# A change to a kernel

A Trainium2 kernel in Tile. Each change is traced through the code before it is run; then its result is given, and at the end why.

## The inputs

From the reference program:

~~~python
D_MODEL = 1024
BATCH = 1
SEQ = 512
DEPTH = 1
CHUNK = 64
Q_BLOCK = 128
EPS = 1e-6
D_FF = 2816
A_HEADS = 8
A_HEAD_DIM = 64
A_Q_W = A_HEADS * A_HEAD_DIM
IDX_HEADS = 8
IDX_DIM = 64
TOPK_MAX = 256
B_HEADS = 8
QK_NOPE = 64
QK_ROPE = 32
V_DIM = 64
Q_LORA = 384
KV_LORA = 256
B_V_W = B_HEADS * V_DIM
ROPE_THETA = 10000.0
NUM_BUCKETS = 32
MAX_DISTANCE = 128
IN_SIZES = (A_Q_W, A_HEAD_DIM, A_HEAD_DIM, IDX_HEADS * IDX_DIM, IDX_DIM, IDX_HEADS,
            Q_LORA, KV_LORA, QK_ROPE, 2 * D_MODEL)
IN_COLS = sum(IN_SIZES)
N_ADA = 9
kernel_name = "hybrid_dsa_mla_macaron_block"
_drawn_inputs = setup_inputs
def setup_inputs(seed: int = 0) -> dict:
    key = jax.random.key(seed)
    ks = jax.random.split(key, 32)
    f32 = jnp.float32
    def nrm(k, shape, fan_in, mult=1.0):
        return jax.random.normal(k, shape, f32) * (mult * fan_in ** -0.5)
    def gain(k, shape):
        return 1.0 + 0.05 * jax.random.normal(k, shape, f32)
    x = jax.random.normal(ks[0], (BATCH, SEQ, D_MODEL), f32)
    c = jax.random.normal(ks[1], (BATCH, D_MODEL), f32)
    start = jax.random.randint(ks[2], (BATCH, 1), 0, 4096, dtype=jnp.int32)
    positions = start + jnp.arange(SEQ, dtype=jnp.int32)[None, :]
    L = DEPTH
    return {
        "x": x,
        "c": c,
        "positions": positions,
        "w_ada": nrm(ks[3], (L, D_MODEL, N_ADA * D_MODEL), D_MODEL, 0.5),
        "b_ada": 0.02 * jax.random.normal(ks[4], (L, N_ADA * D_MODEL), f32),
        "g_ffn1": gain(ks[5], (L, D_MODEL)),
        "w_ffn1_in": nrm(ks[6], (L, D_MODEL, 2 * D_FF), D_MODEL),
        "w_ffn1_down": nrm(ks[7], (L, D_FF, D_MODEL), D_FF),
        "g_mix": gain(ks[8], (L, D_MODEL)),
        "w_in": nrm(ks[9], (L, D_MODEL, IN_COLS), D_MODEL),
        "g_cq": gain(ks[10], (L, Q_LORA)),
        "w_uq": nrm(ks[11], (L, Q_LORA, B_HEADS * (QK_NOPE + QK_ROPE)), Q_LORA),
        "g_ckv": gain(ks[12], (L, KV_LORA)),
        "w_uk": nrm(ks[13], (L, KV_LORA, B_HEADS * QK_NOPE), KV_LORA),
        "w_uv": nrm(ks[14], (L, KV_LORA, B_HEADS * V_DIM), KV_LORA),
        "rel_bias": 0.5 * jax.random.normal(ks[15], (NUM_BUCKETS, A_HEADS), f32),
        "w_o_a": nrm(ks[16], (L, A_Q_W, D_MODEL), A_Q_W),
        "w_o_b": nrm(ks[17], (L, B_V_W, D_MODEL), B_V_W),
        "w_out": nrm(ks[18], (L, D_MODEL, D_MODEL), D_MODEL),
        "g_ffn2": gain(ks[19], (L, D_MODEL)),
        "w_ffn2_in": nrm(ks[20], (L, D_MODEL, 2 * D_FF), D_MODEL),
        "w_ffn2_down": nrm(ks[21], (L, D_FF, D_MODEL), D_FF),
        "g_final": gain(ks[22], (D_MODEL,)),
    }
def setup_inputs(seed=0):
    import zlib
    import numpy as np
    out = dict(_drawn_inputs(seed))
    spreads = {}
    factors = {'b_ada': 3.915,
     'g_ffn1': 6.529,
     'g_mix': 8.0,
     'g_cq': 8.0,
     'w_uq': 3.235,
     'g_ckv': 8.0,
     'w_uk': 3.659,
     'rel_bias': 4.91,
     'g_ffn2': 7.391}
    for name, (base, spread) in spreads.items():
        noise = np.random.default_rng([zlib.crc32(name.encode()), seed]).standard_normal(out[name].shape)
        drawn = base * np.exp(spread * noise) if base else spread * noise
        out[name] = __import__('jax').numpy.asarray(drawn.astype(out[name].dtype))
    for name, factor in factors.items():
        out[name] = (out[name] * factor).astype(out[name].dtype)
    return out
~~~

## The kernel

This version passes the check below. Parts that the changes do not touch are left out, as marked.

~~~python
import contextlib
import math
import numpy as np
import concourse.bass as bass
from concourse import mybir
from concourse.masks import make_identity
F32 = mybir.dt.float32
F32R = mybir.dt.float32r
BF16 = mybir.dt.bfloat16
I32 = mybir.dt.int32
AF = mybir.ActivationFunctionType
ALU = mybir.AluOpType
AX = mybir.AxisListType
P = 128
S = 512
D = 1024
KD = D // P
FF = 2816
NP_FF = FF // P
THIRDS = ((0, 8), (8, 15), (15, 22))
FIRST = 3
NH = 8
NEG = -1e30
EPS = 1e-6
TOPK = 128
LATER = 10 ** 6
ALL = slice(0, S)
HALVES = (slice(0, S // 2), slice(S // 2, S))
SPLIT = 3
URGENT = 2
EARLY = 2
POOL_K = range(1, KD)
POS_AT, T5_0, T5_N, ADA_N = 1, 8, 40, 41
SLOTS = {1: 74, 2: 13}
CAPS = {"x": 8, "h": 16, "hid": 20, "sg": 2, "mt0": 2, "mt256": 2, "nrm": 5, "wst": 3, "whi": 5, "wlo": 5, "ust": 2, "uhi": 2, "ulo": 2, "ada": 3, "junk": 1,
        "sc": 2, "t5m": 8, "t5o": 2, "t5i": 2, "t5d": 1, "t5w": 3, "thr": 2, "posf": 1, "ang": 2, "rope": 2,
        "qi": 8, "ki": 2, "ka": 2, "v": 2, "kr": 2, "qa": 8, "lat": 5, "cq": 10, "vb": 8, "score": 3, "mask": 3,
        "m8": 2, "widx": 1, "rl": 3, "gl": 2, "pair": 8, "pe": 4, "pA": 6, "pTA": 4, "bias": 3, "pB": 6, "pTB": 4,
        "oa": 8, "ob": 8, "gate": 4, "y": 16, "out": 4}
N_BANKS = 8
GATES = (8, 2, 2, 2, 2)
TINY = {"norm": 16, "sc": 1, "top": 4, "mla": 9, "dsa": 9}
BANK_CAPS = {"mm": 6, "rn": 2, "t5": 1, "ix": 2, "mg": 2, "uk": 2, "sa": 2, "sb": 2, "tpa": 1, "tpb": 1, "ava": 1, "avb": 1}
T5_BUCKETS = [15, 14, 13, 12, 11, 10, 9, 8, 7, 6, 5, 4, 3, 2, 1, 0,
              17, 18, 19, 20, 21, 22, 23, 24, 25, 26, 27, 28, 29, 30, 31]
T5_FROM = [-3.0e38, -90, -63, -45, -31, -22, -15, -11, -7, -6, -5, -4, -3, -2, -1, 0,
           1, 2, 3, 4, 5, 6, 7, 8, 12, 16, 23, 32, 46, 64, 91, 3.0e38]
V_BADA, V_G1, V_GM, V_G2, V_GF, V_GCQ, V_GCKV = 0, 72, 80, 88, 96, 104, 107
C_THR, C_FREQ, C_SGN, C_T5S, C_T5W, V_C, V_END = 109, 110, 111, 112, 113, 241, 257
def _mt(w):
    k, m = w.shape
    return w.reshape(k // P, P, m // P, P).transpose(2, 1, 0, 3)
def _prep(inp):
    a = {}
    f = lambda n: np.asarray(inp[n])[0]
    a["xT"] = f("x").T.reshape(KD, P, S)
    a["c"] = np.asarray(inp["c"])
    pos = np.asarray(inp["positions"]).astype(np.int32)
    a["posq"] = np.repeat(pos.reshape(P, 4).T, 32, axis=0)
    a["posk"] = pos.reshape(1, S)
    w = f("w_ada")
    a["w_ada"] = w.T.reshape(72, P, D)
    a["w_ada0"] = np.stack([_mt(w[:, j * P:(j + 1) * P])[0] for k in range(EARLY) for j in (KD + k, k)]).reshape(-1, P, D)
    col = lambda v: np.asarray(v).reshape(-1, P).T
    for n in (1, 2):
        w = _mt(f(f"w_ffn{n}_in"))
        first = np.stack([w[i + NP_FF * j] for i in range(FIRST) for j in (0, 1)])
        a[f"w{n}a"] = first.transpose(2, 1, 0, 3).reshape(KD, P, FIRST * 2 * P)
        a[f"w{n}b"] = np.stack([w[:NP_FF], w[NP_FF:]], axis=1)[FIRST:].reshape(-1, 2, P, KD * P)
        wd = f(f"w_ffn{n}_down").reshape(NP_FF, P, KD, P).transpose(2, 1, 0, 3)
        for t, (lo, hi) in enumerate(THIRDS):
            a[f"w{n}d{t}"] = wd[:, :, lo:hi].reshape(KD, P, (hi - lo) * P)
    w = f("w_in")
    o = np.cumsum([0, 512, 64, 64, 512, 64, 8, 384, 256, 32, 2048])
    qa, ka, va, qi, ki, wi, cq, ckv, kr, gt = (w[:, o[i]:o[i + 1]] for i in range(10))
    a["wia"] = np.concatenate([qi, ki, ka, va, kr, wi], axis=1).reshape(KD, P, 744)
    a["wib"] = _mt(np.concatenate([qa, cq, ckv, gt], axis=1)).reshape(-1, P, KD * P)
    uq = f("w_uq").reshape(384, NH, 96)
    nope = uq[:, :, :64].reshape(384, 512)
    pe = uq[:, :, 64:].reshape(384, 256)
    sw = np.concatenate([uq[:, :, 80:], uq[:, :, 64:80]], axis=2).reshape(384, 256)
    a["wuq"] = _mt(np.concatenate([nope, pe, sw], axis=1)).reshape(8, P, 384)
    a["wuk"] = _mt(f("w_uk")).reshape(4, P, 256)
    a["wuv"] = f("w_uv").reshape(2, P, 512).transpose(1, 0, 2).reshape(P, 1024)
    a["woa"] = _mt(f("w_o_a")).reshape(KD, P, 512)
    a["wob"] = _mt(f("w_o_b")).reshape(KD, P, 512)
    a["wout"] = _mt(f("w_out")).reshape(KD, P, D)
    rb = np.asarray(inp["rel_bias"])
    step = np.zeros((4, 4, 32, 4, NH), rb.dtype)
    for q in range(4):
        step[0, q, :31, q] = step[2, q, :31, q] = rb[T5_BUCKETS]
        step[1, q, 1:31, q] = step[3, q, 1:31, q] = rb[T5_BUCKETS[:-1]]
        step[3, q, 0, q] = rb[T5_BUCKETS[-1]]
    con = np.zeros((P, 4), np.float32)
    p = np.arange(P)
    con[:, 0] = np.array(T5_FROM, np.float32)[p % 32]
    freqs = np.float32(10000.0) ** (np.float32(-2) * np.arange(16, dtype=np.float32) / np.float32(32))
    con[:, 1] = freqs[p % 16]
    con[:, 2] = np.where(p % 32 < 16, -1.0, 1.0)
    con[:, 3] = np.where(p % 32 == 0, 1.0, -1.0)
    a["vecs"] = np.concatenate(
        [col(f("b_ada")), col(f("g_ffn1")), col(f("g_mix")), col(f("g_ffn2")),
         col(inp["g_final"]), col(f("g_cq")), col(f("g_ckv")), con,
         step.reshape(4, P, 32).transpose(1, 0, 2).reshape(P, P),
         np.repeat(col(np.asarray(inp["c"])[0]), 2, axis=1)], axis=1)
    return {k: np.ascontiguousarray(v) for k, v in a.items()}
UNIT = 512
BANK = 0
DSIZE = {F32: 4, F32R: 4, I32: 4, BF16: 2}
class View:
    def __init__(self, buf, chain, p, off, dims, dt):
        self.buf, self.chain, self.p, self.off, self.dims, self.dt = buf, chain, p, off, dims, dt
    def __getitem__(self, idx):
        idx = idx if isinstance(idx, tuple) else (idx,)
# ... lines 115 to 118 left out
        i0 = idx[0]
        if isinstance(i0, slice):
            a, b, _ = i0.indices(p[1] - p[0])
            p = (p[0] + a, p[0] + b)
        else:
            p = (p[0] + i0, p[0] + i0 + 1)
        for n, (st, size) in enumerate(self.dims):
            i = idx[n + 1] if n + 1 < len(idx) else slice(None)
            if isinstance(i, slice):
                a, b, c = i.indices(size)
                off += a * st
# ... lines 130 to 133 left out
    def rearrange(self, pat, **kw):
        dims = None
        if self.dims is not None and len(self.dims) == 1 and pat.startswith("p ("):
            (st, size), j = self.dims[0], next(iter(kw.values()))
            dims = [(st * (size // j), j), (st, size // j)]
        return View(self.buf, self.chain + [("rearrange", pat, kw)], self.p, self.off, dims, self.dt)
    def bitcast(self, dt):
        return View(self.buf, self.chain + [("bitcast", dt)], self.p, self.off, self.dims, dt)
    @property
    def n(self):
        return math.prod(s for _, s in self.dims)
    def box(self):
        if self.dims is None:
            return 0, 1 << 30, 0, 1 << 30
        return (*self.p, self.off, self.off + sum(st * (s - 1) for st, s in self.dims) + 1)
    def real(self):
        ap = self.buf.base()
        for kind, *a in self.chain:
            if kind == "get":
                ap = ap[a[0]]
            elif kind == "bitcast":
                ap = ap.bitcast(a[0])
            else:
                ap = ap.rearrange(a[0], **a[1])
        return ap
class Buf(View):
    def __init__(self, name, shape, dt, tag, fixed=None):
        dims, st = [], 1
        for d in reversed(shape[1:]):
            dims.insert(0, (st, d))
            st *= d
        super().__init__(self, [], (0, shape[0]), 0, dims, dt)
        self.name, self.shape, self.tag, self.fixed = name, shape, tag, fixed
        self.units = -(-st * DSIZE[dt] // (4 * UNIT)) if fixed is None else 0
        self.writes, self.reads, self.left, self.slot, self.where = [], [], 0, None, None
        self.freed, self.queued, self.group = 0.0, False, []
    def base(self):
        return self.slot if self.fixed is None else self.fixed
# ... lines 172 to 174 left out
def _overlap(a, b):
    return a[0] < b[1] and b[0] < a[1] and a[2] < b[3] and b[2] < a[3]
def _covers(a, b):
    return a[0] <= b[0] and a[1] >= b[1] and a[2] <= b[2] and a[3] >= b[3]
class Engine:
    def __init__(self, plan, name, nc_engine):
        self.plan, self.name, self.nc_engine = plan, name, nc_engine
    def __getattr__(self, fn):
        return lambda *a, **k: self.plan.record(self.name, self.nc_engine, fn, a, k)
class Plan:
    AHEAD, SHARE = 120.0, 0.7
    LAT = {"pe": 200.0, "act": 135.0, "dve": 130.0, "pool": 100.0, "dma": 910.0}
    LAT_TO = {("pe", "pe"): 0.0, ("act", "pe"): 165.0, ("dve", "pe"): 256.0, ("dve", "pool"): 155.0,
              ("act", "dma"): 70.0, ("dve", "dma"): 70.0, ("pe", "dma"): 70.0, ("dma", "pe"): 1000.0}
    def __init__(self, nc):
        self.ops, self.prio, self.wait, self.urgent = [], 0, None, ()
        self.tensor, self.scalar = Engine(self, "pe", nc.tensor), Engine(self, "act", nc.scalar)
        self.vector, self.gpsimd = Engine(self, "dve", nc.vector), Engine(self, "pool", nc.gpsimd)
        self.sync = Engine(self, "sp", nc.sync)
    @contextlib.contextmanager
    def after(self, op):
        self.wait = op
        yield
        self.wait = None
    def record(self, eng, nc_engine, fn, args, kw):
# ... lines 200 to 209 left out
        op.prio, self.prio, op.urgent = self.prio, self.prio + 1, self.urgent and eng in self.urgent
# ... lines 211 to 237 left out
        if eng == "pe":
            self.last_pe = op
        if self.wait and op.eng == "dma":
            deps[id(self.wait)] = self.wait
        op.bufs = list(bufs.values())
# ... lines 243 to 257 left out
        small = any(v.n == 1 and v.buf is not ins[0].buf for v in ins[1:])
# ... lines 259 to 270 left out
    def order(self):
# ... lines 272 to 288 left out
        while len(done) < len(self.ops):
# ... lines 290 to 335 left out
            for u in op.users:
                u.left -= 1
                lat = self.LAT_TO.get((e, u.eng), self.LAT[e])
                u.ready = max(u.ready, op.end + lat)
                if not u.left:
                    ready[u.eng].append(u)
        return sorted(done, key=lambda o: o.start)
    def slot_time(self, b, tags, head, live):
        if tags[b.tag][head[b.tag]] is not b:
            return 1e18
        if len(live[b.tag]) >= (CAPS.get(b.tag) or BANK_CAPS[b.tag]):
            return 1e18
        return min((t for c in self.classes(b) for t, i in self.free[c]), default=1e18)
    @staticmethod
    def classes(b):
        return (BANK,) if b.tag in BANK_CAPS else [c for c in SLOTS if c >= b.units]
    def take(self, b, live, s):
        for c in self.classes(b):
            now = [f for f in self.free[c] if f[0] <= s]
            if now:
                f = min(now)
                self.free[c].remove(f)
                b.where = (c, f[1])
                live[b.tag].append(b)
                return
    def give(self, b, live):
        self.free[b.where[0]].append((b.freed, b.where[1]))
        live[b.tag].remove(b)
    def issue(self, cp, pp):
        banks = [pp.tile([P, S], F32, name=f"bank{i}") for i in range(N_BANKS)]
        real = lambda v: v.real() if isinstance(v, View) else v
        for op in self.order():
            for b in op.allocs:
                if b.slot is None:
                    c, i = b.where
                    b.slot = banks[i] if c == BANK else cp.tile(list(b.shape), b.dt, name=b.name, tag=f"slot{c}_{i}", bufs=1)
            op.fn(*[real(v) for v in op.args], **{k: real(v) for k, v in op.kw.items()})
class Block:
    def __init__(self, tc, nc, A, out):
        self.tc, self.real_nc, self.A, self.out = tc, nc, A, out
        self.nc = Plan(nc)
    def g(self, name, dt=F32, shape=(P, S), tag=None):
        return Buf(name, tuple(shape), dt, tag)
    def small(self, kind, n=4):
        ring = self.tiny.setdefault(kind, [[], 0])
        if len(ring[0]) < TINY[kind]:
            name = f"tiny_{kind}{len(ring[0])}"
            ring[0].append(Buf(name, (P, 16), F32, None, self.cp.tile([P, 16], F32, name=name)))
        ring[1] += 1
        return ring[0][(ring[1] - 1) % TINY[kind]][:, 0:n]
    def bank(self, name, tag):
        return Buf(name, (P, S), F32, tag)
    @contextlib.contextmanager
    def later(self):
        self.nc.prio += LATER
        yield
        self.nc.prio -= LATER
    @contextlib.contextmanager
    def urgent(self, *engines):
        self.nc.urgent = engines or ("act", "dve", "pe")
        yield
        self.nc.urgent = ()
    def split(self, hi, lo, src):
        self.nc.scalar.copy(hi, src)
        self.nc.vector.tensor_tensor(lo, src, hi.bitcast(F32), op=ALU.subtract)
    def weights(self, src, name, n=D, tag="w"):
        w = D if tag == "w" else S
        st = self.g(f"ws_{name}", shape=(P, w), tag=tag + "st")
        hi = self.g(f"wh_{name}", F32R, shape=(P, w), tag=tag + "hi")
        lo = self.g(f"wl_{name}", F32R, shape=(P, w), tag=tag + "lo")
        self.nc.sync.dma_start(st[:, :n], src)
        self.split(hi[:, :n], lo[:, :n], st[:, :n])
        return hi, lo
    def mm3(self, ps, wh, wl, xh, xl, start, stop, hh=True):
        mm = self.nc.tensor.matmul
        if hh:
            mm(ps, wh, xh, start=start, stop=False)
        mm(ps, wh, xl, start=False, stop=False)
        mm(ps, wl, xh, start=False, stop=stop)
    def proj(self, w, x, nk, name, tag, cols=ALL):
        hi, lo = w
        ps = self.bank(name, tag)
        for k in range(nk):
            c = slice(k * P, (k + 1) * P)
            self.mm3(ps[:, cols], hi[:, c], lo[:, c], x[k][0][:, cols], x[k][1][:, cols], k == 0, k == nk - 1)
        return ps
    def squares(self, norm, t, cols=ALL):
        nc = self.nc
        n = norm["n"] = norm["n"] + 1
        if n == 1:
            norm["acc"] = self.g(f"acc_{norm['name']}", tag="nrm")
            nc.scalar.activation(norm["acc"], t, AF.Square)
            return
        sq = self.g(f"sq_{norm['name']}{n}", tag="nrm")
        nc.scalar.activation(sq[:, cols], t[:, cols], AF.Square)
        nc.vector.tensor_tensor(norm["acc"][:, cols], norm["acc"][:, cols], sq[:, cols], op=ALU.add)
    def rms(self, norm, cols=ALL):
        nc = self.nc
        name = f"{norm['name']}_{cols.start}"
        j0, j1 = cols.start // P, cols.stop // P
        ms = self.bank(f"ms_{name}", "rn")
        for j in range(j0, j1):
            nc.tensor.matmul(ms[:, 2 * j:2 * j + 2], norm["acc"][:, j * P:(j + 1) * P], self.ones_n[norm["dim"]],
                             start=True, stop=True)
        v, y, t = (self.small("norm", j1 - j0) for c in "vyt")
        h = self.small("norm", j1 - j0).bitcast(I32)
        V = nc.vector
        V.tensor_scalar(v, ms[:, 2 * j0:2 * j1:2], EPS, None, op0=ALU.add)
        V.tensor_scalar(h, v.bitcast(I32), 1, None, op0=ALU.logical_shift_right)
        V.tensor_scalar(y.bitcast(I32), h, -1, 0x5f3759df, op0=ALU.mult, op1=ALU.add)
        for _ in range(3):
            V.tensor_tensor(t, y, y, op=ALU.mult)
            V.scalar_tensor_tensor(t, t, -0.5, v, op0=ALU.mult, op1=ALU.mult)
            V.scalar_tensor_tensor(y, t, 1.5, y, op0=ALU.add, op1=ALU.mult)
        dg = self.g(f"dg_{name}", tag="nrm")
        for j in range(j0, j1):
            V.tensor_scalar(dg[:, j * P:(j + 1) * P], self.ident, y[:, j - j0:j - j0 + 1], None, op0=ALU.mult)
        r = self.bank(f"r_{name}", "rn")
        nc.tensor.matmul(r[:, cols], self.ones, dg[:, cols], start=True, stop=True)
        return r
    def norm(self, dim, name):
        return {"dim": dim, "name": name, "n": 0}
    def rms_of(self, tiles, dim, name):
        norm = self.norm(dim, name)
        for t in tiles:
            self.squares(norm, t)
        return self.rms(norm)
    def residual(self, name, tile, weights):
        norm = self.norm(D, name)
        for d in range(KD - SPLIT):
            tile(d, weights(d), ALL)
            self.squares(norm, self.x[d])
        w = [weights(d) for d in range(KD - SPLIT, KD)]
        r = []
        for cols in HALVES:
            for d in range(KD - SPLIT, KD):
                with self.urgent("act", "dve"):
                    tile(d, w[d - KD + SPLIT], cols)
                    self.squares(norm, self.x[d], cols)
            with self.urgent():
                r.append((cols, self.rms(norm, cols)))
        return r
    def modulated(self, h, x, r, a, sh, cols, pool):
        nc = self.nc
        hi, lo = (t[:, cols] for t in h)
        t = self.g(f"m{h[0].name}_{cols.start}", shape=(P, cols.stop - cols.start), tag=f"mt{cols.start}")
        nc.vector.scalar_tensor_tensor(t, x[:, cols], a, r[:, cols], op0=ALU.mult, op1=ALU.mult)
        nc.scalar.activation(hi, t, AF.Identity, bias=sh)
        if pool:
            nc.gpsimd.tensor_scalar(t, t, sh, None, op0=ALU.add)
            nc.gpsimd.tensor_tensor(lo, t, hi.bitcast(F32), op=ALU.subtract)
        else:
            nc.vector.scalar_tensor_tensor(lo, t, sh, hi.bitcast(F32), op0=ALU.add, op1=ALU.subtract)
    def first_group(self, name, site, r, src, n, widths, before=None):
        first = [self.bank(f"{name}_{m}", "mm") for m in range(len(widths))]
        h = []
        for k in range(KD):
            wh, wl = self.weights(src[k], f"{name}{k}", n)
            if before:
                before(k)
            a = self.a[:, site * 8 + k:site * 8 + k + 1]
            sh = self.mod[:, site * 24 + k:site * 24 + k + 1]
            h.append(tuple(self.g(f"{name}{c}{k}", F32R, tag="h") for c in "hl"))
            if k == 0 and len(r) > 1:
                self.nc.gpsimd.memset(h[0][0][:, HALVES[1]].bitcast(F32), 0.0)
            for cols, rr in r:
                with self.urgent() if k < URGENT else contextlib.nullcontext():
                    self.modulated(h[k], self.x[k], rr, a, sh, cols, site == 0 and k in POOL_K)
                for m, w in enumerate(widths):
                    c = slice(m * P, m * P + w)
                    start = k == 0 and cols.start == 0
                    if start:
                        self.nc.tensor.matmul(first[m][:w], wh[:, c], h[0][0], start=True, stop=False)
                    self.mm3(first[m][:w, cols], wh[:, c], wl[:, c], h[k][0][:, cols], h[k][1][:, cols],
                             False, k == KD - 1 and cols.stop == S, not start)
        return first, h
    def ada(self, j):
        w = self.g(f"ada{j}", shape=(P, D), tag="ada")
        self.nc.sync.dma_start(w, self.A["w_ada"][j])
        junk = self.g(f"junk{j}", BF16, shape=(P, D), tag="junk")
        self.nc.vector.tensor_tensor_reduce(
            out=junk, in0=w, in1=self.sc, scale=1.0, scalar=self.vecs[:, V_BADA + j:V_BADA + j + 1],
            op0=ALU.mult, op1=ALU.add, accum_out=self.mod[:, j:j + 1])
    def ada_early(self, i, j):
        nc = self.nc
        w = self.g(f"ada{j}", shape=(P, D), tag="ada")
        nc.sync.dma_start(w, self.A["w_ada0"][i])
        ps = self.bank(f"ada{j}p", "t5")
        for k in range(KD):
            nc.tensor.matmul(ps[:, 0:2], w[:, k * P:(k + 1) * P], self.scc[:, 2 * k:2 * k + 2], start=k == 0,
                             stop=k == KD - 1)
        nc.vector.tensor_tensor(self.mod[:, j:j + 1], ps[:, 0:1], self.vecs[:, V_BADA + j:V_BADA + j + 1], op=ALU.add)
    def gain(self, n, g0, k0, k1):
        self.nc.vector.scalar_tensor_tensor(
            self.a[:, n * 8 + k0:n * 8 + k1], self.mod[:, 24 * n + 8 + k0:24 * n + 8 + k1], 1.0,
            self.vecs[:, g0 + k0:g0 + k1], op0=ALU.add, op1=ALU.mult)
    def t5_setup(self):
        nc = self.nc
        V = nc.vector
        pi = self.g("posi", I32, shape=(P, P), tag="t5i")
        pk = self.g("posk", I32, shape=(1, S), tag="t5i")
        nc.sync.dma_start(pk, self.A["posk"])
        nc.sync.dma_start(pi, self.A["posq"])
        con = lambda c: self.vecs[:, c:c + 1]
        d = self.g("t5d", shape=(P, 64), tag="t5d")
        w = self.vecs[:, C_T5W:C_T5W + P]
        V.tensor_tensor(d[:, 0:32], w[:, 0:32], w[:, 32:64], op=ALU.subtract)
        V.scalar_tensor_tensor(d[:, 32:64], w[:, 96:128], con(C_T5S), w[:, 64:96], op0=ALU.mult, op1=ALU.add)
        V.tensor_scalar(d[:, 32:64], d[:, 32:64], 0.5, None, op0=ALU.mult)
        self.t5 = [self.g(f"t5w{i}", BF16, shape=(P, 64), tag="t5w") for i in range(3)]
        for i in range(3):
            V.tensor_copy(self.t5[i], d)
            if i < 2:
                V.tensor_tensor(d, d, self.t5[i], op=ALU.subtract)
        self.thr = self.g("thr", shape=(P, P), tag="thr")
        self.thn = self.g("thn", shape=(P, P), tag="thr")
        V.tensor_scalar(self.thr, pi, con(C_THR), None, op0=ALU.add)
        V.tensor_scalar(self.thn, self.thr, -1.0, 0.5, op0=ALU.mult, op1=ALU.add)
        self.posf = self.g("posf", tag="posf")
        V.tensor_copy(self.posf[0:1], pk)
        ps = self.bank("posp", "t5")
        nc.tensor.matmul(ps, self.ones[0:1, :], self.posf[0:1], start=True, stop=True)
        V.tensor_copy(self.posf, ps)
    def t5_rows(self, it):
        nc = self.nc
        b, n = it // 8, P * (it // 8 + 1)
        ms = [self.g(f"t5m{it}_{e}", BF16, shape=(P, 2, S), tag="t5m") for e in range(2)]
        for j in range(4):
            c = slice(4 * it + j, 4 * it + j + 1)
            m = ms[j % 2][:, j // 2, :n]
            if j % 2:
                nc.scalar.activation(m, self.posf[:, :n], AF.Sign, bias=self.thn[:, c])
            else:
                nc.vector.tensor_scalar(m, self.posf[:, :n], self.thr[:, c], None, op0=ALU.is_ge)
        ps = self.bank(f"t5p{it}", "t5")
        for i in range(3):
            for j in range(4):
                w = self.t5[i][:, 32 * (j % 2):32 * (j % 2) + 32]
                nc.tensor.matmul(ps[32 * j:32 * j + 32, :n], w, ms[j % 2][:, j // 2, :n], start=i == 0, stop=i == 2)
        o = self.g(f"t5o{it}", tag="t5o")
        nc.scalar.copy(o[:, :n], ps[:, :n])
        nc.sync.dma_start(self.bias_d[b][(it % 8) * P:(it % 8 + 1) * P, :], o[:, :n])
    def rope_tables(self):
        nc = self.nc
        V = nc.vector
        ang = self.g("ang", tag="ang")
        k = self.g("angk", tag="ang")
        V.tensor_scalar(ang, self.posf, self.vecs[:, C_FREQ:C_FREQ + 1], None, op0=ALU.mult)
        magic = float(1.5 * 2 ** 23)
        c1 = float(np.float32(6.28125))
        c2 = float(np.round((2 * math.pi - c1) * 2 ** 20) / 2 ** 20)
        c3 = float(np.float32(2 * math.pi - c1 - c2))
        for s in (1024.0, 1.0):
            V.tensor_scalar(k, ang, 1.0 / (2 * math.pi * s), magic, op0=ALU.mult, op1=ALU.add)
            V.tensor_scalar(k, k, -magic, None, op0=ALU.add)
            for c in (c1, c2, c3):
                V.scalar_tensor_tensor(ang, k, -c * s, ang, op0=ALU.mult, op1=ALU.add)
        V.tensor_scalar(ang, ang, 3.1415925, -3.1415925, op0=ALU.min, op1=ALU.max)
        self.sin, self.cos = self.g("sin", tag="rope"), self.g("cos", tag="rope")
        nc.scalar.activation(self.sin, ang, AF.Sin)
        nc.scalar.activation(k, ang, AF.Abs)
        V.tensor_scalar(k, k, -1.0, math.pi / 2, op0=ALU.mult, op1=ALU.add)
        nc.scalar.activation(self.cos, k, AF.Sin)
        V.tensor_scalar(self.sin, self.sin, self.vecs[:, C_SGN:C_SGN + 1], None, op0=ALU.mult)
    def swiglu(self, n, site, r, before_group=None, fill=None, after_group=None):
        nc, A = self.nc, self.A
        first, h = self.first_group(f"f{n}", site, r, A[f"w{n}a"], 2 * FIRST * P, [P] * (2 * FIRST), before_group)
        if after_group:
            after_group()
        hid = [None] * NP_FF
        def gated(i, pg, pu):
            sg = self.g(f"sg{n}_{i}", tag="sg")
            nc.scalar.activation(sg, pg, AF.Silu)
            nc.vector.tensor_tensor(sg, sg, pu, op=ALU.mult)
            hi, lo = self.g(f"hh{n}_{i}", F32R, tag="hid"), self.g(f"hl{n}_{i}", F32R, tag="hid")
            self.split(hi, lo, sg)
            hid[i] = (hi, lo)
        for i in range(FIRST):
            gated(i, first[2 * i], first[2 * i + 1])
        for t, (i0, i1) in enumerate(THIRDS):
            for i in range(max(i0, FIRST), i1):
                wg = self.weights(A[f"w{n}b"][i - FIRST, 0], f"{n}g{i}")
                pg = self.proj(wg, h, KD, f"pg{n}_{i}", "mm")
                wu = self.weights(A[f"w{n}b"][i - FIRST, 1], f"{n}u{i}")
                pu = self.proj(wu, h, KD, f"pu{n}_{i}", "mm")
                gated(i, pg, pu)
                if fill:
                    fill()
            def weights(d):
                return self.weights(A[f"w{n}d{t}"][d], f"{n}d{t}_{d}", (i1 - i0) * P)
            def tile(d, w, cols=ALL):
                ps = self.proj(w, hid[i0:i1], i1 - i0, f"pd{n}_{t}{d}_{cols.start}", "mm", cols)
                gt = self.gt[:, site * 8 + d:site * 8 + d + 1]
                x = self.x[d][:, cols]
                nc.vector.scalar_tensor_tensor(x, ps[:, cols], gt, x, op0=ALU.mult, op1=ALU.add)
                if fill and cols.start == 0:
                    fill()
            if t < 2:
                for d in range(KD):
                    tile(d, weights(d))
        return self.residual(f"n{n + n // 2}", tile, weights)
    def stacked(self, q, base, src, swap, scale=1.0):
        nc = self.nc
        rows = src[base:base + 64]
        h, l = (q[64:128], q[0:64]) if swap else (q[0:64], q[64:128])
        nc.scalar.mul(h, rows, scale)
        nc.vector.scalar_tensor_tensor(l, rows, scale, h.bitcast(F32), op0=ALU.mult, op1=ALU.subtract)
    def doubled(self, name, base, src, tag):
        nc = self.nc
        kh, kl = self.g(f"{name}h", F32R, tag=tag), self.g(f"{name}l", F32R, tag=tag)
        rows = src[base:base + 64]
        ob = 64 - base
        nc.scalar.copy(kh[base:base + 64], rows)
        nc.vector.tensor_copy(kh[ob:ob + 64], kh[base:base + 64].bitcast(F32))
        nc.vector.tensor_tensor(kl[base:base + 64], rows, kh[base:base + 64].bitcast(F32), op=ALU.subtract)
        nc.scalar.copy(kl[ob:ob + 64], kl[base:base + 64].bitcast(F32))
        return kh, kl
    def mixing(self, r):
        nc, A = self.nc, self.A
        V = nc.vector
        widths = [P] * 5 + [104]
        first, h = self.first_group("hm", 1, r, A["wia"], 744, widths)
# ... lines 658 to 685 left out
        R = slice(64, 96)
# ... lines 687 to 711 left out
        def in_tile(m, tag="mm"):
            return self.proj(self.weights(A["wib"][m], f"ib{m}"), h, KD, f"ib{m}", tag)
# ... lines 714 to 725 left out
        def gate(m):
            t = self.g(f"gl{m}", tag="gl")
            nc.scalar.copy(t, in_tile(9 + m, "mg"))
            state["gate"] = nc.sync.dma_start(self.gate_d[m], t)
        def top_k(b):
            n = P * (b + 1)
            sc = scores[b]
            for i in range(TOPK // 8):
                m8 = self.small("top", 8)
                V.max(m8, sc[:, :n])
                V.match_replace(out=sc[:, :n], in_to_replace=m8, in_values=sc[:, :n], imm_value=-3.0e38)
            mk = self.g(f"mask{b}", BF16, shape=(P, n), tag="mask")
            V.tensor_scalar(mk[:, :n], sc[:, :n], -2.0e38, NEG, op0=ALU.is_gt, op1=ALU.mult)
            masks.append(mk)
        def latent(tiles, n, gcol, name):
            r = self.rms_of(tiles, n, name)
            o = []
            for k, x in enumerate(tiles):
                V.scalar_tensor_tensor(x, x, self.vecs[:, gcol + k:gcol + k + 1], r, op0=ALU.mult, op1=ALU.mult)
                hi, lo = self.g(f"{name}h{k}", F32R, tag="cq"), self.g(f"{name}l{k}", F32R, tag="cq")
                self.split(hi, lo, x)
                o.append((hi, lo))
            return o
# ... lines 749 to 764 left out
        def uq(m):
            return self.proj(self.weights(A["wuq"][m], f"uq{m}", 384, "u"), cq, 3, f"uq{m}", "uk")
        def rotary(grp):
            pe, sw = uq(4 + grp), uq(6 + grp)
            t = self.g(f"pe{grp}", tag="rl")
            u = self.g(f"pu{grp}", tag="rl")
            V.tensor_tensor(t, pe, self.cos, op=ALU.mult)
            V.tensor_tensor(u, sw, self.sin, op=ALU.mult)
            V.tensor_tensor(t, t, u, op=ALU.add)
            hi, lo = self.g(f"peh{grp}", F32R, tag="pe"), self.g(f"pel{grp}", F32R, tag="pe")
            self.split(hi, lo, t)
            return hi, lo
# ... lines 777 to 797 left out
        def mla_scores(hd, qh, ql, kh, kl):
            K = slice(0, 96)
# ... lines 800 to 896 left out
        def mla_first(hd):
            if hd % 4 == 0:
                state["pe"] = rotary(hd // 4)
            if hd % 2 == 0:
                heads.extend(mla_pair(hd // 2, state["pe"]))
            return mla_scores(hd, *heads[hd])
        def dsa_next(item):
            if state["prev"]:
                dsa_values(*state["prev"])
            state["prev"] = (*item, dsa_scores(*item)) if item else None
# ... lines 907 to 940 left out
        for d in range(KD):
            self.x[d] = self.g(f"x2_{d}", tag="x")
        def tile(d, w, cols):
            ps = self.proj(w, y, KD, f"out{d}_{cols.start}", "mm", cols)
            x = self.x[d]
            if cols.start == 0:
                with nc.after(state["last"]):
                    nc.sync.dma_start(x, self.x_d[d])
            V.scalar_tensor_tensor(x[:, cols], ps[:, cols], self.gt[:, 8 + d:9 + d], x[:, cols],
                                   op0=ALU.mult, op1=ALU.add)
        return self.residual("n2", tile, lambda d: self.weights(A["wout"][d], f"out{d}"))
    def split_rows(self, hi, lo, ps, rows):
        self.nc.scalar.copy(hi[0:64], ps[rows])
        self.nc.vector.tensor_tensor(lo[0:64], ps[rows], hi[0:64].bitcast(F32), op=ALU.subtract)
    def run(self):
        tc, nc, A = self.tc, self.nc, self.A
        with (
            tc.tile_pool(name="sb", bufs=1) as cp,
            tc.tile_pool(name="ps", bufs=1, space=bass.MemoryType.PSUM) as pp,
            tc.tile_pool(name="dr", bufs=1, space=bass.MemoryType.DRAM) as dram,
            tc.manual_schedule(),
        ):
            def c(name, shape, dt=F32):
                return Buf(name, shape, dt, None, cp.tile(list(shape), dt, name=name))
            def d(name, shape):
                return Buf(name, shape, F32, None, dram.tile(list(shape), F32, name=name))
            ident = cp.tile([P, P], F32, name="ident")
            make_identity(self.real_nc, ident)
            self.ident = Buf("ident", (P, P), F32, None, ident)
            self.vecs = c("vecs", (P, V_END))
            self.identb = c("identb", (P, P), BF16)
            self.ones = c("ones", (P, P))
            self.cmask = c("cmask", (P, P), BF16)
            self.mod, self.a, self.gt = c("mod", (P, 72)), c("a", (P, 24)), c("gt", (P, 24))
            self.ones_n = {n: c(f"ones{n}", (P, 2)) for n in (D, 384, 256)}
            self.tiny, self.cp = {}, cp
            self.gate_d = [d(f"g_d{k}", (P, S)) for k in range(2 * KD)]
            self.x_d = [d(f"x_d{k}", (P, S)) for k in range(KD)]
            self.bias_d = [d(f"bias{b}", (P * NH, P * (b + 1))) for b in range(4)]
            r = self.first_block()
            r = self.mixing(r)
            r = self.swiglu(2, 2, r)
            for cols, rr in r:
                for k in range(KD):
                    o = self.g(f"o{k}_{cols.start}", shape=(P, S // 2), tag="out")
                    nc.vector.scalar_tensor_tensor(o, self.x[k][:, cols], self.vecs[:, V_GF + k:V_GF + k + 1],
                                                   rr[:, cols], op0=ALU.mult, op1=ALU.mult)
                    nc.sync.dma_start(self.out[k][:, cols], o)
            nc.issue(cp, pp)
    def first_block(self):
        nc, A = self.nc, self.A
        nc.vector.memset(self.ones, 1.0)
        warm = self.small("norm")
        nc.scalar.activation(warm, self.ones[:, 0:4], AF.Silu)
        nc.sync.dma_start(self.vecs, A["vecs"])
        row = self.g("c", shape=(1, D), tag="sc")
        nc.sync.dma_start(row, A["c"])
        self.scc = self.small("sc", 16)
        nc.scalar.activation(self.scc, self.vecs[:, V_C:V_END], AF.Silu)
        self.x = [self.g(f"x{k}", tag="x") for k in range(KD)]
        for k in range(KD):
            if k == POS_AT:
                self.t5_setup()
            nc.sync.dma_start(self.x[k], A["xT"][k])
        nc.vector.tensor_copy(self.identb, self.ident)
        for n, t in self.ones_n.items():
            nc.vector.memset(t, 1.0 / n)
        nc.vector.memset(self.cmask, 0.0)
        nc.vector.memset(self.cmask[0:64, 64:128], NEG)
        with self.urgent():
            r = [(ALL, self.rms_of(self.x, D, "n0"))]
        if POS_AT == KD:
            self.t5_setup()
        def first_ada(k):
            if k == EARLY - 1:
                self.sc = self.g("sc", shape=(P, D), tag="sc")
                for i in range(2):
                    ps = self.bank(f"sc{i}", "t5")
                    c = slice(i * S, (i + 1) * S)
                    nc.tensor.matmul(ps, self.ones[0:1, :], row[:, c], start=True, stop=True)
                    nc.scalar.activation(self.sc[:, c], ps, AF.Silu)
            for i, j in enumerate((8 + k, k)):
                if k < EARLY:
                    self.ada_early(2 * k + i, j)
                else:
                    self.ada(j)
            self.gain(0, V_G1, k, k + 1)
        todo = [16 + i for i in range(56)]
        rows = list(range(32))
        state = {"n": 0}
        def fill():
            state["n"] += 1
            n = state["n"]
            with nc.after(nc.last_pe):
                while todo and 56 - len(todo) < max(min(2 * n, 8), 56 * n / ADA_N):
                    j = todo.pop(0)
                    self.ada(j)
                    s = j // 24
                    if j % 24 == 23:
                        nc.vector.tensor_scalar(self.gt[:, 8 * s:8 * s + 8], self.mod[:, j - 7:j + 1],
                                                1.0 if s == 1 else 0.5, None, op0=ALU.mult)
                    if j % 24 == 15:
                        self.gain(s, (V_G1, V_GM, V_G2)[s], 0, 8)
            while rows and 32 - len(rows) < T5_0 + (32 - T5_0) * n / T5_N:
                self.t5_rows(rows.pop(0))
        def bias():
            for it in range(T5_0):
                self.t5_rows(rows.pop(0))
        r = self.swiglu(1, 0, r, first_ada, fill, bias)
        assert not todo and not rows
        with self.later():
            self.rope_tables()
        return r
def kernel(**inputs):
    import concourse.bacc as _bacc
    import concourse.tile as _tile
    from concourse.bass_utils import run_bass_kernel_spmd as _run
    nc = _bacc.Bacc("TRN2", target_bir_lowering=False, num_devices=1)
    prep = _prep(inputs)
    arrays, A = {}, {}
    for name, a in prep.items():
        arrays[f"in_{name}_dram"] = a
        A[name] = nc.dram_tensor(f"in_{name}_dram", a.shape, mybir.dt.from_np(a.dtype), kind="ExternalInput").ap()
    out = nc.dram_tensor("out_0_dram", (KD, P, S), F32, kind="ExternalOutput").ap()
    with _tile.TileContext(nc) as tc:
        Block(tc, nc, A, out).run()
    r = _run(nc, [arrays], core_ids=[0])
    got = r.results[0]["out_0_dram"]
    return np.ascontiguousarray(got.reshape(D, S).T)[None]
~~~

## The check

Each version is built for the chip and then run in the instruction-level simulator with its race detector on. The run must end, and the outputs must be finite and agree with the reference within bounds. A version can fail by a data race, a semaphore race, a deadlock, NaN or inf, wrong values, a read of memory that it has not written, or a refusal by the build. The simulator fills memory that was never written with NaN and refuses most reads of bytes that still belong to an earlier tile. Tile gives a tile its slot at its first write; tiles of one tag take their slots in the order in which the code first writes them, while other ready work may be reordered; a deadlock over slots is found when the kernel is built. The race detector takes semaphore waits and drains, with what follows from them, as order. Queue order serves between TensorE's matmuls and transposes, except in the row-tile case below; on another engine it does not order a compute instruction's write after an earlier compute instruction's read, whatever the distance. It also counts as data races, when nothing orders them, two engines on one PSUM bank and 32-partition quadrant, reads included; two matmuls from different row tiles of one tiling mode into one bank and quadrant; and two Pool instructions in which different Q7 cores both read or both write the same 16 partitions, the cores being counted from each operand's start partition. A wait on an engine's compute instruction covers its earlier compute instructions. Most reads of SBUF or PSUM bytes last written under another tensor's name are refused, padding included.

## Change 1, to the kernel above

~~~diff
--- before.py
+++ after.py
@@ -28,8 +28,6 @@
 HALVES = (slice(0, S // 2), slice(S // 2, S))
 SPLIT = 3
 URGENT = 2
-EARLY = 2
-POOL_K = range(1, KD)
 POS_AT, T5_0, T5_N, ADA_N = 1, 8, 40, 41
 SLOTS = {1: 74, 2: 13}
 CAPS = {"x": 8, "h": 16, "hid": 20, "sg": 2, "mt0": 2, "mt256": 2, "nrm": 5, "wst": 3, "whi": 5, "wlo": 5, "ust": 2, "uhi": 2, "ulo": 2, "ada": 3, "junk": 1,
@@ -39,14 +37,14 @@
         "oa": 8, "ob": 8, "gate": 4, "y": 16, "out": 4}
 N_BANKS = 8
 GATES = (8, 2, 2, 2, 2)
-TINY = {"norm": 16, "sc": 1, "top": 4, "mla": 9, "dsa": 9}
+TINY = {"norm": 16, "top": 4, "mla": 9, "dsa": 9}
 BANK_CAPS = {"mm": 6, "rn": 2, "t5": 1, "ix": 2, "mg": 2, "uk": 2, "sa": 2, "sb": 2, "tpa": 1, "tpb": 1, "ava": 1, "avb": 1}
 T5_BUCKETS = [15, 14, 13, 12, 11, 10, 9, 8, 7, 6, 5, 4, 3, 2, 1, 0,
               17, 18, 19, 20, 21, 22, 23, 24, 25, 26, 27, 28, 29, 30, 31]
 T5_FROM = [-3.0e38, -90, -63, -45, -31, -22, -15, -11, -7, -6, -5, -4, -3, -2, -1, 0,
            1, 2, 3, 4, 5, 6, 7, 8, 12, 16, 23, 32, 46, 64, 91, 3.0e38]
 V_BADA, V_G1, V_GM, V_G2, V_GF, V_GCQ, V_GCKV = 0, 72, 80, 88, 96, 104, 107
-C_THR, C_FREQ, C_SGN, C_T5S, C_T5W, V_C, V_END = 109, 110, 111, 112, 113, 241, 257
+C_THR, C_FREQ, C_SGN, C_T5S, C_T5W, V_END = 109, 110, 111, 112, 113, 241
 def _mt(w):
     k, m = w.shape
     return w.reshape(k // P, P, m // P, P).transpose(2, 1, 0, 3)
@@ -58,9 +56,7 @@
     pos = np.asarray(inp["positions"]).astype(np.int32)
     a["posq"] = np.repeat(pos.reshape(P, 4).T, 32, axis=0)
     a["posk"] = pos.reshape(1, S)
-    w = f("w_ada")
-    a["w_ada"] = w.T.reshape(72, P, D)
-    a["w_ada0"] = np.stack([_mt(w[:, j * P:(j + 1) * P])[0] for k in range(EARLY) for j in (KD + k, k)]).reshape(-1, P, D)
+    a["w_ada"] = f("w_ada").T.reshape(72, P, D)
     col = lambda v: np.asarray(v).reshape(-1, P).T
     for n in (1, 2):
         w = _mt(f(f"w_ffn{n}_in"))
@@ -101,8 +97,7 @@
     a["vecs"] = np.concatenate(
         [col(f("b_ada")), col(f("g_ffn1")), col(f("g_mix")), col(f("g_ffn2")),
          col(inp["g_final"]), col(f("g_cq")), col(f("g_ckv")), con,
-         step.reshape(4, P, 32).transpose(1, 0, 2).reshape(P, P),
-         np.repeat(col(np.asarray(inp["c"])[0]), 2, axis=1)], axis=1)
+         step.reshape(4, P, 32).transpose(1, 0, 2).reshape(P, P)], axis=1)
     return {k: np.ascontiguousarray(v) for k, v in a.items()}
 UNIT = 512
 BANK = 0
@@ -380,7 +375,7 @@
         ring = self.tiny.setdefault(kind, [[], 0])
         if len(ring[0]) < TINY[kind]:
             name = f"tiny_{kind}{len(ring[0])}"
-            ring[0].append(Buf(name, (P, 16), F32, None, self.cp.tile([P, 16], F32, name=name)))
+            ring[0].append(Buf(name, (P, 8), F32, None, self.cp.tile([P, 16], F32, name=name)))
         ring[1] += 1
         return ring[0][(ring[1] - 1) % TINY[kind]][:, 0:n]
     def bank(self, name, tag):
@@ -419,12 +414,13 @@
             c = slice(k * P, (k + 1) * P)
             self.mm3(ps[:, cols], hi[:, c], lo[:, c], x[k][0][:, cols], x[k][1][:, cols], k == 0, k == nk - 1)
         return ps
-    def squares(self, norm, t, cols=ALL):
+    def squares(self, norm, t, cols=ALL, first=False):
         nc = self.nc
         n = norm["n"] = norm["n"] + 1
         if n == 1:
             norm["acc"] = self.g(f"acc_{norm['name']}", tag="nrm")
-            nc.scalar.activation(norm["acc"], t, AF.Square)
+        if n == 1 or first:
+            nc.scalar.activation(norm["acc"][:, cols], t[:, cols], AF.Square)
             return
         sq = self.g(f"sq_{norm['name']}{n}", tag="nrm")
         nc.scalar.activation(sq[:, cols], t[:, cols], AF.Square)
@@ -475,22 +471,18 @@
             with self.urgent():
                 r.append((cols, self.rms(norm, cols)))
         return r
-    def modulated(self, h, x, r, a, sh, cols, pool):
+    def modulated(self, h, x, r, a, sh, cols):
         nc = self.nc
         hi, lo = (t[:, cols] for t in h)
         t = self.g(f"m{h[0].name}_{cols.start}", shape=(P, cols.stop - cols.start), tag=f"mt{cols.start}")
         nc.vector.scalar_tensor_tensor(t, x[:, cols], a, r[:, cols], op0=ALU.mult, op1=ALU.mult)
         nc.scalar.activation(hi, t, AF.Identity, bias=sh)
-        if pool:
-            nc.gpsimd.tensor_scalar(t, t, sh, None, op0=ALU.add)
-            nc.gpsimd.tensor_tensor(lo, t, hi.bitcast(F32), op=ALU.subtract)
-        else:
-            nc.vector.scalar_tensor_tensor(lo, t, sh, hi.bitcast(F32), op0=ALU.add, op1=ALU.subtract)
-    def first_group(self, name, site, r, src, n, widths, before=None):
+        nc.vector.scalar_tensor_tensor(lo, t, sh, hi.bitcast(F32), op0=ALU.add, op1=ALU.subtract)
+    def first_group(self, name, site, r, src, n, widths, before=None, w0=None):
         first = [self.bank(f"{name}_{m}", "mm") for m in range(len(widths))]
         h = []
         for k in range(KD):
-            wh, wl = self.weights(src[k], f"{name}{k}", n)
+            wh, wl = w0 if w0 and not k else self.weights(src[k], f"{name}{k}", n)
             if before:
                 before(k)
             a = self.a[:, site * 8 + k:site * 8 + k + 1]
@@ -500,7 +492,7 @@
                 self.nc.gpsimd.memset(h[0][0][:, HALVES[1]].bitcast(F32), 0.0)
             for cols, rr in r:
                 with self.urgent() if k < URGENT else contextlib.nullcontext():
-                    self.modulated(h[k], self.x[k], rr, a, sh, cols, site == 0 and k in POOL_K)
+                    self.modulated(h[k], self.x[k], rr, a, sh, cols)
                 for m, w in enumerate(widths):
                     c = slice(m * P, m * P + w)
                     start = k == 0 and cols.start == 0
@@ -516,15 +508,6 @@
         self.nc.vector.tensor_tensor_reduce(
             out=junk, in0=w, in1=self.sc, scale=1.0, scalar=self.vecs[:, V_BADA + j:V_BADA + j + 1],
             op0=ALU.mult, op1=ALU.add, accum_out=self.mod[:, j:j + 1])
-    def ada_early(self, i, j):
-        nc = self.nc
-        w = self.g(f"ada{j}", shape=(P, D), tag="ada")
-        nc.sync.dma_start(w, self.A["w_ada0"][i])
-        ps = self.bank(f"ada{j}p", "t5")
-        for k in range(KD):
-            nc.tensor.matmul(ps[:, 0:2], w[:, k * P:(k + 1) * P], self.scc[:, 2 * k:2 * k + 2], start=k == 0,
-                             stop=k == KD - 1)
-        nc.vector.tensor_tensor(self.mod[:, j:j + 1], ps[:, 0:1], self.vecs[:, V_BADA + j:V_BADA + j + 1], op=ALU.add)
     def gain(self, n, g0, k0, k1):
         self.nc.vector.scalar_tensor_tensor(
             self.a[:, n * 8 + k0:n * 8 + k1], self.mod[:, 24 * n + 8 + k0:24 * n + 8 + k1], 1.0,
@@ -597,9 +580,10 @@
         V.tensor_scalar(k, k, -1.0, math.pi / 2, op0=ALU.mult, op1=ALU.add)
         nc.scalar.activation(self.cos, k, AF.Sin)
         V.tensor_scalar(self.sin, self.sin, self.vecs[:, C_SGN:C_SGN + 1], None, op0=ALU.mult)
-    def swiglu(self, n, site, r, before_group=None, fill=None, after_group=None):
+    def swiglu(self, n, site, r, before_group=None, w0=None, fill=None, after_group=None):
         nc, A = self.nc, self.A
-        first, h = self.first_group(f"f{n}", site, r, A[f"w{n}a"], 2 * FIRST * P, [P] * (2 * FIRST), before_group)
+        first, h = self.first_group(f"f{n}", site, r, A[f"w{n}a"], 2 * FIRST * P, [P] * (2 * FIRST),
+                                    before_group, w0)
         if after_group:
             after_group()
         hid = [None] * NP_FF
@@ -995,35 +979,36 @@
         nc.sync.dma_start(self.vecs, A["vecs"])
         row = self.g("c", shape=(1, D), tag="sc")
         nc.sync.dma_start(row, A["c"])
-        self.scc = self.small("sc", 16)
-        nc.scalar.activation(self.scc, self.vecs[:, V_C:V_END], AF.Silu)
+        self.sc = self.g("sc", shape=(P, D), tag="sc")
+        for i in range(2):
+            ps = self.bank(f"sc{i}", "t5")
+            c = slice(i * S, (i + 1) * S)
+            nc.tensor.matmul(ps, self.ones[0:1, :], row[:, c], start=True, stop=True)
+            nc.scalar.activation(self.sc[:, c], ps, AF.Silu)
         self.x = [self.g(f"x{k}", tag="x") for k in range(KD)]
-        for k in range(KD):
-            if k == POS_AT:
-                self.t5_setup()
-            nc.sync.dma_start(self.x[k], A["xT"][k])
-        nc.vector.tensor_copy(self.identb, self.ident)
-        for n, t in self.ones_n.items():
-            nc.vector.memset(t, 1.0 / n)
-        nc.vector.memset(self.cmask, 0.0)
-        nc.vector.memset(self.cmask[0:64, 64:128], NEG)
-        with self.urgent():
-            r = [(ALL, self.rms_of(self.x, D, "n0"))]
-        if POS_AT == KD:
-            self.t5_setup()
+        norm = self.norm(D, "n0")
+        r = []
+        for h, cols in enumerate(HALVES):
+            for k in range(KD):
+                if h * KD + k == POS_AT:
+                    self.t5_setup()
+                nc.sync.dma_start(self.x[k][:, cols], A["xT"][k][:, cols])
+                with self.urgent():
+                    self.squares(norm, self.x[k], cols, k == 0)
+            with self.urgent():
+                r.append((cols, self.rms(norm, cols)))
+            if h == 0:
+                nc.vector.tensor_copy(self.identb, self.ident)
+                for n, t in self.ones_n.items():
+                    nc.vector.memset(t, 1.0 / n)
+                nc.vector.memset(self.cmask, 0.0)
+                nc.vector.memset(self.cmask[0:64, 64:128], NEG)
+                first = self.weights(A["w1a"][0], "f10", 2 * FIRST * P)
+                self.ada(8)
         def first_ada(k):
-            if k == EARLY - 1:
-                self.sc = self.g("sc", shape=(P, D), tag="sc")
-                for i in range(2):
-                    ps = self.bank(f"sc{i}", "t5")
-                    c = slice(i * S, (i + 1) * S)
-                    nc.tensor.matmul(ps, self.ones[0:1, :], row[:, c], start=True, stop=True)
-                    nc.scalar.activation(self.sc[:, c], ps, AF.Silu)
-            for i, j in enumerate((8 + k, k)):
-                if k < EARLY:
-                    self.ada_early(2 * k + i, j)
-                else:
-                    self.ada(j)
+            if k:
+                self.ada(8 + k)
+            self.ada(k)
             self.gain(0, V_G1, k, k + 1)
         todo = [16 + i for i in range(56)]
         rows = list(range(32))
@@ -1046,7 +1031,7 @@
         def bias():
             for it in range(T5_0):
                 self.t5_rows(rows.pop(0))
-        r = self.swiglu(1, 0, r, first_ada, fill, bias)
+        r = self.swiglu(1, 0, r, first_ada, first, fill, bias)
         assert not todo and not rows
         with self.later():
             self.rope_tables()
~~~

### Trace

1. Hunks in order.
 - Constants: `EARLY`, `POOL_K`, `V_C` and the tiny kind `"sc"` go. `V_END` becomes 241.
 - `_prep`: `w_ada0` goes, and the 16 columns of repeated `c` leave `vecs`.
 - `small`: the Buf becomes (P, 8) over the same [P, 16] tile.
 - `squares`: gains `first`; the first square writes only `cols`.
 - `modulated`: the Pool branch goes, and VectorE always writes `lo`.
 - `first_group` and `swiglu`: gain `w0`, ready weights for k = 0.
 - `ada_early`: removed, with its use of bank tag `t5`.
 - `first_block`: `sc` is built at the top. x is loaded by column halves, with squares and `rms` per half. The memsets of `ones_n` and `cmask`, the copy into `identb`, the first weights and `ada(8)` sit under `if h == 0:`.
 - `first_ada`: `ada(8 + k)` for k above 0, then `ada(k)`.

2. Constants and `vecs`. The columns are 72 + 8 + 8 + 8 + 8 + 3 + 2 = 109, then 4 of `con` = 113, then 128 = 241. This equals `V_END`, and `C_T5W` = 113 still matches. `self.scc`, `w_ada0`, `V_C` and `POOL_K` lose all their printed users in the same diff. The hunk is consistent.

3. `small`. The printed requests are n = 4, 8 (`top`) and j1 - j0, which is 2 for a half. The only request for 16 was `self.small("sc", 16)`, which is removed. The slice `[:, 0:n]` stays inside 8 columns, so it closes.

4. `squares`, first trips. Half 0, k = 0: n becomes 1, `acc_n0` is made and `acc[:, 0:256]` is written from `x[0][:, 0:256]`. k = 1 to 7: `sq` tiles are written and added on columns 0 to 256. Half 1, k = 0: n is 9 and `first` is true, so `acc[:, 256:512]` is written before it is added to. k = 15 of the flat count (the last) adds `x[7]` on 256:512. Is a column of `acc` read before its write? `rms` for half 0 takes j = 0, 1, columns 0 to 256; half 1 takes j = 2, 3. All are written. In `residual` the first call has `cols=ALL`, so the whole `acc` is written there as before.

5. `rms` operands, half 0. The matmul is `nc.tensor.matmul(ms[:, 2 * j:2 * j + 2], norm["acc"][:, j * P:(j + 1) * P], self.ones_n[norm["dim"]],`. Its inputs are `acc` and `ones_n[1024]`; later steps read `self.ident` and `self.ones`. `ident` is filled by `make_identity` in `run`. `self.ones` is filled by the first line of `first_block`, `nc.vector.memset(self.ones, 1.0)`. Who fills `ones_n[1024]`?
 `run` makes it with `self.ones_n = {n: c(f"ones{n}", (P, 2)) for n in (D, 384, 256)}`, a `cp.tile` with no write. The one printed write is `nc.vector.memset(t, 1.0 / n)`.

6. Where that write stands. In the kernel before the change the memset loop comes ahead of `r = [(ALL, self.rms_of(self.x, D, "n0"))]`. After it, one trip with h = 0 runs: eight x loads and squares, then `r.append((cols, self.rms(norm, cols)))`, and only then `if h == 0:` with the memsets. So the two matmuls of half 0 (j = 0 and 1) are recorded before the memset of `ones1024`. Half 1 is recorded after it and is covered.

7. Could the planner move the memset ahead of the matmuls? `Plan.record` and `order` are partly left out, so their dependency lines cannot be read. What is printed: each Buf keeps `self.writes, self.reads`, and `_overlap` compares boxes. A list of reads serves to hold a later write behind an earlier read. The code depends on such an order: `V.scalar_tensor_tensor(y, t, 1.5, y, ...)` and the tiny ring rewrite bytes that earlier recorded operations read. With that edge, the memset becomes a successor of both half-0 matmuls, and no schedule can put it first. A read recorded earlier than every write has no write to depend on, so nothing delays it either. `issue` then emits the operations in planned order, and the matmul reaches Tile with `ones1024` unwritten.

8. What the matmul meets. `ones1024` is a tile with no first write at that point; Tile gives a tile its slot at its first write, and the memory holds the simulator's fill of NaN. The read is of bytes that no instruction has written. The NaN would go through `ms` into `v`, `y`, `dg` and `r`, but the read comes before that. The Trainium skill's PSUM page says a `first_mm` matmul overwrites its output; that makes `ms` itself defined, yet it does not supply the stationary or moving operand. The finding stands.

9. The other moved writes. `identb` and `cmask` are also written after the half-0 `rms`; `rms` uses `self.ident` and `self.ones`, not these. `t5_setup` runs at flat index 1 and reads `vecs`, `ones`, `posi` and `posk`, all written by then. No second fault of this kind there.

10. `sc` at the top. `row` and `sc` share tag `sc`, cap 2, so both live together. Each half of `sc` comes from a K = 1 matmul with `ones[0:1]`, then Silu from PSUM. `ada(8)` is recorded after both, and reads all 1024 columns. Closed.

11. `modulated` and `first_group` with two halves at site 0. `len(r) > 1` now holds, so Pool zeroes `h[0][0][:, 256:512]` before the full-width start matmul; half 1 then rewrites those columns. `mm3` with `not start` skips the duplicate term for half 0 only. For half 1, k = 0, all three matmuls accumulate. The last trip, k = 7, stops with `cols.stop == S`. The new VectorE form has one PSUM-free pair of inputs, `t` and `hi`, and a pointer `sh`, all starting at partition 0. It is legal.

12. Banks. Six `mm` plus two `rn` make 8, and tag `t5` may need a ninth. Can they block each other? `sc0`, `sc1` and `posp` wait only on DMA, PE and their evacuation; a held `t5` bank frees without needing `mm` or `rn`. `sc` is needed for `h[0]`, so it precedes the first `mm` allocation. The bias rows can wait until an `rn` bank is returned. No cycle is seen in the printed lines.

13. `first_ada` and `w0`. At k = 0, `ada(8)` is already recorded and `ada(0)` follows, then `gain` reads `mod[:, 8]`. At k = 3, `ada(11)` and `ada(3)`; at k = 7, `ada(15)` and `ada(7)`. The 16 columns are complete, and `todo` starts at 16. `w0 if w0 and not k` uses the ready pair at k = 0. `swiglu(2, 2, r)` leaves `w0` None.

14. Weighing. One fault is met, and the recorded order puts it ahead of everything downstream: the half-0 matmuls read `ones1024`, whose only write is recorded later. The reservation is the unseen dependency code, which could in principle hoist the memset; the printed `reads` list speaks against it. NaN would be the result if the read were let through, so E ranks second. The forecast is a read of memory that was never written.

Verdict before the run: it reads memory that it has not written, or goes out of bounds (chance of passing: 6 in 100).

### Result

The version read memory that it had not written, or went out of bounds.

~~~text
RuntimeError: Attempt to read data for sbuf tensor ones1024_77 (id: 14) accessed memory that's uninitialized
~~~

## Trying a fix

Steps 5 and 6 found this: `ones1024_77` is `ones_n[1024]`, read by the half-0 matmuls of `rms` before its memset under `if h == 0:` is recorded. A repair must record that fill ahead of both halves; `identb` and `cmask` have no such early reader.

~~~diff
--- before.py
+++ after.py
@@ -987,4 +987,6 @@
             nc.scalar.activation(self.sc[:, c], ps, AF.Silu)
         self.x = [self.g(f"x{k}", tag="x") for k in range(KD)]
+        for n, t in self.ones_n.items():
+            nc.vector.memset(t, 1.0 / n)
         norm = self.norm(D, "n0")
         r = []
@@ -1000,6 +1002,4 @@
             if h == 0:
                 nc.vector.tensor_copy(self.identb, self.ident)
-                for n, t in self.ones_n.items():
-                    nc.vector.memset(t, 1.0 / n)
                 nc.vector.memset(self.cmask, 0.0)
                 nc.vector.memset(self.cmask[0:64, 64:128], NEG)
~~~

The three memsets are now recorded before any call of `rms`, so each matmul on `ones1024` has a write to depend on. They need no slot, bank or new tile. The half-split x loads, two held `rn` banks beside six `mm`, and the `t5` bank could still hide a fault, since the first error stopped the run early. The bank accounts of step 12 close in the printed lines, which makes a pass likely. Chance of passing: 88 in 100.

The patched version passed the check.

The run confirms that `ones1024` is now written before `rms` reads it, and the check found no second fault; the patched version was not run on a chip. That the planner keeps the matmuls behind a memset recorded earlier rests on `record` and `order`, which are partly left out; the passing run bears it out for this build. The patch cures the fault and gives up only where three memsets were parked. If "must record that fill ahead of both halves" is read as ahead of the whole loop, it asks too much: the fill need only precede the half-0 `r.append((cols, self.rms(norm, cols)))`. Moving `ones384` and `ones256` was not tested alone.

## Why change 1 failed

The rule comes from the code and the message: SBUF bytes that a matmul reads must be written before they are first read. In the kernel before the change, the memset loop stood ahead of `self.rms_of(self.x, D, "n0")`, and that placement protected the read.

A chip would be harmed too (not run): as issued, the sums of squares for the first 256 columns are multiplied by whatever SBUF holds instead of 1/1024.

The trace in hindsight. The forecast was right, and by the real cause. Step 6 decided it.

Step 12 is false in saying that `sc0`, `sc1` and `posp` "wait only on DMA, PE and their evacuation". All three matmuls read `self.ones`, written by a VectorE memset, and `posp` also reads `self.posf[0:1]`, written by `V.tensor_copy(self.posf[0:1], pk)`. They wait on VectorE too.

Step 7 rested on `record` and `order`, which are left out; its "no schedule can put it first" was inferred from the printed `reads` list. The failing run settles that doubt for this build: the read came before the write. The trace named no second fault, and the patched version showed none.

To carry over. When a change splits a stage into halves and parks constant setup between them, list every constant tile the first half already reads, and confirm that its write is recorded before that half reads it.
